# Convolution and pooling mixer followed by a routed 32-expert MoE

A Trainium2 kernel in Tile, and a series of changes to it. Each change is traced through the code, then its result is given.

The kernel normalises the input, projects it, and forms convolution and windowed-pooling channels that are kept in `ysp`; a Python `Background` object interleaves that side work with the matmuls. An output projection with residual and normalisation fills `h1d`, and a router writes per-expert token entries into `tabd`. The MoE part walks 32 positions, whose blocks after the first come from `BLOCKS` through `PERM`: weights are streamed into `erp`, `rap` and two `XG` tiles, split into high and low `F32R` parts, and multiplied into six PSUM banks. Rows are gathered into five `XG` tiles, transposed into `xtp` tiles, and scattered to `yd`, from which the last loop forms the output. Tile derives the semaphores from the order of reads and writes in the code, and pool slots limit how far loads run ahead.

## The inputs

The reference program's inputs, by name, type and shape:

~~~text
x: float32 [1, 1024, 2048]
meta_tokens: float32 [16, 2048]
ln_in_g: float32 [2048]
ln_in_b: float32 [2048]
w_in: float32 [1, 2048, 3072]
b_in: float32 [1, 3072]
conv_w: float32 [1, 31, 1, 1024]
conv_b: float32 [1, 1024]
conv_ln_g: float32 [1, 1024]
conv_ln_b: float32 [1, 1024]
pool_w: float32 [1, 4, 256, 256]
pool_b: float32 [1, 4, 256]
pool_scale: float32 [1, 1024]
w_out: float32 [1, 2048, 2048]
b_out: float32 [1, 2048]
ln_mix_g: float32 [1, 2048]
ln_mix_b: float32 [1, 2048]
router_group_w: float32 [1, 2048, 4]
router_group_b: float32 [1, 4]
router_expert_w: float32 [1, 2048, 32]
router_expert_b: float32 [1, 32]
w_gate: float32 [1, 32, 2048, 512]
w_up: float32 [1, 32, 2048, 512]
w_down: float32 [1, 32, 512, 2048]
ln_ffn_g: float32 [1, 2048]
ln_ffn_b: float32 [1, 2048]
~~~

## The kernel

This version passes the check below. Parts that the changes do not touch are left out, as marked.

~~~python
from collections import deque
from contextlib import ExitStack
import numpy as np
import concourse.bass as bass
import concourse.tile as tile
from concourse import mybir
from concourse._compat import with_exitstack
F32 = mybir.dt.float32
F32R = mybir.dt.float32r
BF = mybir.dt.bfloat16
I32 = mybir.dt.int32
U32 = mybir.dt.uint32
AF = mybir.ActivationFunctionType
OP = mybir.AluOpType
AX = mybir.AxisListType
D = 2048
SEQ = 1024
NM = 16
L = SEQ + NM
CC = 1024
TAPS = 31
WINDOWS = (2, 4, 8, 16)
NE = 32
EPG = 8
NG = 4
HID = 512
ALPHA = 2.0 ** 0.25
EPS = 1e-5
P = 128
PIECES = ((0, 256), (256, 528), (528, 1040))
SEGS = (((0, 256, 16),), ((256, 272, 0), (272, 528, 272)), ((528, 1040, 528),))
PTAPS = 8
NT = 14
NT2 = 2
LDVE = (3,)
CI = (2, 0, 1, 3, 4, 5, 6, 7, 8)
NRAW = 10
NER = 8
NRB = 6
NXG = 5
NOV = 48
YL, YS = 6, 4
RLN, RSN = 3, 6
PM = 9.0
PW1 = 36.0
FT = (4.0, 6.0, 8.0, 10.0)
LOOK = 4
POOL_LO = 4
BLOCKS = ([((False, 0, 128), (False, 128, 96)), ((False, 0, 128), (True, 128, 64)), ((False, 0, 128), (True, 128, 32))]
          + [((False, 0, 128),)] * 4 + [((False, 0, 96),)] * 7 + [((True, 0, 64),)] * 5
          + [((True, 0, 48),)] * 3 + [((True, 0, 32),)] * 9)
_BIG = [4, 3, 5, 1, 6, 7, 8, 0, 9, 10, 11, 2, 12, 13]
PERM = [31]
for _i in range(17):
    PERM += [14 + _i] + _BIG[_i:_i + 1]
TGS = ((0, 3), (3, 6), (6, 8))
NONE = 1 << 20
@with_exitstack
def trunk_kernel(ctx, tc, xcat, gin, bin_, grow, brow, w_in, b_in, conv_w, conv_b, cln_g, cln_b,
# ... lines 60 to 63 left out
    def fr(ap):
        return ap.bitcast(F32)
    def bc(ap_row, off, n, parts=P):
        return bass.AP(tensor=ap_row.tensor, offset=ap_row.offset + off, ap=[[0, parts], [1, n]])
    cst = ctx.enter_context(tc.tile_pool(name="cst", bufs=1))
    sm = ctx.enter_context(tc.tile_pool(name="sm", bufs=2))
    dr = ctx.enter_context(tc.tile_pool(name="dr", bufs=1, space=bass.MemoryType.DRAM))
    ps = ctx.enter_context(tc.tile_pool(name="ps", bufs=6, space=bass.MemoryType.PSUM))
    def mm():
        return ps.tile([P, 512], F32, name="mm", tag="mm")
    def ms():
        return ps.tile([P, 512], F32, name="ms", tag="ms", bufs=2)
    convd = dr.tile([8, P, SEQ], F32, name="convd")
    ysp = dr.tile([16, P, SEQ], F32, name="ysp")
    browd = dr.tile([P, 16], F32, name="browd")
    h1d = dr.tile([SEQ, D], F32, name="h1d")
    tabd = dr.tile([(SEQ + P) * NE, 4], I32, name="tabd")
    yd = dr.tile([2 * SEQ, D], F32, name="yd")
    left = ExitStack()
    stream = left.enter_context(tc.tile_pool(name="stream", bufs=3))
    tp = left.enter_context(tc.tile_pool(name="tp", bufs=NT))
    lp = left.enter_context(tc.tile_pool(name="lp", bufs=3))
    mxs = ExitStack()
    mx = mxs.enter_context(tc.tile_pool(name="mx", bufs=1))
    right = ExitStack()
    hp = right.enter_context(tc.tile_pool(name="hp", bufs=1, side="right"))
    class Background:
        def __init__(self):
            self.q, self.late, self.now, self.credit = deque(), [], 0, 0.0
        def add(self, cost, f, *a):
            self.q.append((cost, f, a))
        def after(self, n, f, *a):
            self.late.append((self.now + n, f, a))
        def tick(self, gain, dt=5.2):
            self.now += dt
            while True:
# ... lines 100 to 115 left out
        def advance(self):
            if self.late:
                x = min(self.late, key=lambda x: x[0])
                self.late.remove(x)
                x[1](*x[2])
            else:
                self.force()
        def flush(self):
            while self.q or self.late:
                self.advance()
    bg = Background()
    topen, more = {}, []
    def tt(shape, dt=F32):
        while True:
            if len(topen) < NT:
                t = tp.tile(shape, dt, name="t", tag="t")
                topen[id(t)] = t
                return t
            if more and len(more) < 1 + NT2 and int(np.prod(shape[1:])) <= 512:
                t = more[0].tile(shape, dt, name="t", tag="t")
                more.append(t)
                return t
            bg.advance()
    def done(*ts):
        for t in ts:
            if topen.pop(id(t), None) is None:
                more[1:] = [x for x in more[1:] if x is not t]
    def col(src, n, name):
        t = cst.tile([P, n], F32, name=name)
        CL.append((t, src))
        return t
    CL = []
    XT = {}
    hh, hl = [], []
    for q in range(3):
        hh.append(hp.tile([P, 4, L], F32R, name=f"hh{q}"))
        hl.append(hp.tile([P, 4, L], F32R, name=f"hl{q}"))
    xs_ = ExitStack()
    xsp = xs_.enter_context(tc.tile_pool(name="xsp", bufs=1, side="right"))
    LQ = deque((i, c) for i in range(3, 9) for c in range(4))
    def ln_load(i, cs=range(4)):
        r0, n = (0, NM) if i == 0 else (NM + (i - 1) * P, P)
        src = xcat[r0:r0 + n].rearrange("t (c f) -> t c f", c=4)
        if i in (1, 2):
            t = xsp.tile([P, 4, 512], F32, name=f"x{i}")
# ... lines 161 to 163 left out
        if i == 0:
            lt = [lp.tile([P, 14 + L], F32, name="l", tag="l") for _ in range(2)]
# ... lines 166 to 170 left out
    def ln_pump():
        while LQ and len(topen) < NT:
            i, c = LQ.popleft()
            ln_load(i, (c,))
    ln_load(1)
    ln_load(2)
    ident = cst.tile([P, P], F32, name="ident")
    jp = cst.tile([P, P], I32, name="jp")
    nc.gpsimd.iota(jp, pattern=[[1, P]], base=0, channel_multiplier=-1)
    nc.vector.tensor_scalar(ident, jp, 0.0, None, op0=OP.is_equal)
    epst = cst.tile([P, 1], F32, name="epst")
# ... lines 182 to 185 left out
    cwt = mx.tile([P, 8, TAPS], F32, name="cwt")
# ... lines 187 to 192 left out
    xstat = cst.tile([P, 2, 9], F32, name="xstat")
    xars = cst.tile([P, 2, 9], F32, name="xars")
    invc = mx.tile([P, P], F32, name="invc")
    nc.gpsimd.memset(invc, 1.0 / CC)
    def aggr_ops(sts, mean, rs):
        m = len(sts)
        mv = sm.tile([P, m, 2], F32, name=f"mv{m}", tag=f"mv{m}")
        ve, nv, y2 = (sm.tile([P, m], F32, name=f"{x}{m}", tag=f"{x}{m}") for x in ("ve", "nv", "y2"))
        gi = sm.tile([P, m], I32, name=f"gi{m}", tag=f"gi{m}")
        v, var = nc.vector, mv[:, :, 1]
        ops = []
        def add(f, *a, **k):
            ops.append(lambda: f(*a, **k))
# ... lines 206 to 222 left out
    def aggr(sts, mean, rs):
        for f in aggr_ops(sts, mean, rs):
            f()
    LST = {}
    def ln_stats(i):
        n = NM if i == 0 else P
        LST[i] = (sm.tile([P, 4, 6], F32, name="st", tag="st", bufs=4), n)
        for c in range(4):
            nc.vector.bn_stats(out=LST[i][0][:n, c, :], in_=XT[i][c][:n])
    def ln_aggr(tiles):
        c0, c1 = CI[tiles[0]], CI[tiles[-1]] + 1
        aggr([LST[i] for i in tiles], xstat[:, 0, c0:c1], xstat[:, 1, c0:c1])
# ... lines 235 to 240 left out
    conv_acc = [mx.tile([P, 512], F32, name=f"cacc{h}") for h in range(2)]
    conv_mean = [mx.tile([P, 512], F32, name=f"cmean{h}") for h in range(2)]
    ltmp = conv_acc + conv_mean
    lcount = [0]
    def ln_block(tiles, k0, kn):
        ln_evac(tiles, k0, kn, ln_turn(tiles, k0, kn, ms()))
# ... lines 247 to 283 left out
    class Stream:
# ... lines 285 to 289 left out
        def load(self, last):
            while self.nr <= min(last, len(self.srcs) - 1):
                t = stream.tile([P, 1024], F32, name="raw", tag="raw")
# ... lines 293 to 295 left out
        def at(self, j, pop=True):
            while self.ns < min(j + self.sl + 1, 2 * len(self.srcs)):
                self.load(self.ns // 2 + self.rl)
                s = self.ns
                src = self.raws[s // 2][:, (s % 2) * 512:(s % 2 + 1) * 512]
                pool = self.pools[s % len(self.pools)]
                h = pool.tile([P, 512], F32R, name="whi", tag="whi")
                l = pool.tile([P, 512], F32R, name="wlo", tag="wlo")
                nc.scalar.activation(h, src, AF.Copy)
                self.lo(s).tensor_tensor(l, src, fr(h), op=OP.subtract)
                self.hl[s] = (h, l)
                self.ns += 1
            return self.hl.pop(j) if pop else None
    lopen = []
    def ltile():
# ... lines 311 to 313 left out
        return lp.tile([P, 14 + L], F32, name="l", tag="l"), lopen[-1]
# ... lines 315 to 317 left out
    UORD = [6, 7, 4, 5, 2, 3, 0, 1]
# ... lines 319 to 322 left out
    PB = {}
    VT = {}
# ... lines 325 to 350 left out
    def conv_pool_add(a, t):
        nc.gpsimd.tensor_tensor(a, a, t, op=OP.add)
        done(t)
# ... lines 354 to 398 left out
    MB, RB_, SQ = {}, {}, {}
# ... lines 400 to 404 left out
    def cln_load(c, h):
        x_ = tt([P, 512])
        nc.sync.dma_start(x_, convd[c, :, h * 512:(h + 1) * 512])
        return x_
    def cln_sq(c, h):
        x_ = cln_load(c, h)
        def s1_():
            nc.vector.tensor_tensor(x_, x_, MB[h], op=OP.subtract)
            bg.after(4.0, s2_)
# ... lines 414 to 455 left out
        def s2_():
            nc.scalar.activation(x_, x_, AF.Silu, scale=clg[:, c:c + 1], bias=clb[:, c:c + 1])
            bg.after(4.0, s3_)
# ... lines 459 to 469 left out
    PW, DT = {}, {}
    ydone = set()
    def pool_weights(g):
        raw = tt([P, 2, 256])
        nc.sync.dma_start(raw, pool_w[g])
        h_ = tt([P, 2, 256], F32R)
        l_ = tt([P, 2, 256], F32R)
        nc.scalar.activation(h_, raw, AF.Copy)
        nc.vector.tensor_tensor(l_, raw, fr(h_), op=OP.subtract)
        done(raw)
        PW[g] = (h_, l_)
    def u_done(uc):
        u, VT["u", uc, "open"] = ltile()
        for p_, segs in enumerate(SEGS):
            b0 = PIECES[p_][0]
            for c0, c1, t0 in segs:
                nc.scalar.activation(u[:, t0:t0 + c1 - c0], PB[16 + uc, p_][:, c0 - b0:c1 - b0],
                                     AF.Identity, bias=bin_t[:, 16 + uc:17 + uc])
        VT["u", uc] = u
        if uc % 2:
            g = uc // 2
            if g:
                bg.add(0.6, pool_weights, g)
            for h in range(2):
                for kk in range(2):
                    if g or h == 0:
                        bg.add(0.6 * (g + 3), pool_window, g, kk, h)
                    else:
                        bg.after(PW1 + 4.0 * kk, pool_window, g, kk, h)
    def pool_window(g, kk, h):
        u = VT["u", 2 * g + kk]
        w = WINDOWS[g]
        t0 = NM + 512 * h
        src, base, span = u, 0, 1
        while span < w:
            need = t0 - (w - 2 * span)
            s_ = tt([P, 528])
            n = t0 + 512 - need
            nc.vector.tensor_tensor(s_[:, :n], src[:, need - base:need - base + n],
                                    src[:, need - base - span:need - base - span + n], op=OP.add)
            if src is not u:
                done(src)
            src, base, span = s_, need, 2 * span
        nc.vector.scalar_tensor_tensor(src[:, :512], src[:, :512], 1.0 / w, u[:, t0:t0 + 512],
                                       op0=OP.mult, op1=OP.subtract)
        dh = tt([P, 512], F32R)
        dl = tt([P, 512], F32R)
        nc.scalar.activation(dh, src[:, :512], AF.Copy)
        DT[g, kk, h] = (dh, dl)
        def s2_():
            nc.vector.tensor_tensor(dl, src[:, :512], fr(dh), op=OP.subtract)
            done(src)
            if kk:
                bg.after(6.0 if g else PM, pool_mm, g, 0, h)
                bg.after(9.0 if g else PM + 3, pool_mm, g, 1, h)
        bg.after(4.0, s2_)
        if h:
            VT["u", 2 * g + kk, "open"][0] = True
    def pool_mm(g, e, h):
        wh, wl = PW[g]
        p_ = mm()
        for kk in range(2):
            dh, dl = DT[g, kk, h]
            es = slice(e * P, (e + 1) * P)
            nc.tensor.matmul(p_, wh[:, kk, es], dh, start=kk == 0, stop=False)
            nc.tensor.matmul(p_, wh[:, kk, es], dl, start=False, stop=False)
# ... lines 536 to 550 left out
    PAIRS = ((1, 2), (0, 3, 4), (5, 6), (7, 8))
    GROUPS = [[(2 * g, 2) for g in range(8)], [(g, 1) for g in range(16)],
              [(2 * g, 2) for g in range(8)], [(2 * g, 2) for g in range(8)]]
    def ln_step(n, g):
        if n == 0:
            ln_evac(PAIRS[0], *GROUPS[0][g], T0[g])
        else:
            ln_block(PAIRS[n], *GROUPS[n][g])
            ln_pump()
        f = g * 8 // len(GROUPS[n])
        if (g + 1) * 8 % len(GROUPS[n]) or n + 1 == len(PAIRS):
            return
        nx = PAIRS[n + 1]
        if f == 0:
            ln_stats(nx[-2])
        elif f == 2:
            if nx[0] == 0:
                ln_stats(0)
            ln_stats(nx[-1])
        elif f == 4:
            ln_aggr(nx)
        elif f in (5, 6, 7):
            for c in ((0,), (1,), (2, 3))[f - 5]:
                ln_scale(nx, c)
# ... lines 575 to 590 left out
    for g in range(8):
        if g % 2 == 0:
            ln_scale((1, 2), g // 2)
        T0.append(ln_turn((1, 2), 2 * g, 2, mm() if g < 6 else ms()))
    s1.at(0, pop=False)
    xs_.close()
    hp3 = right.enter_context(tc.tile_pool(name="hp3", bufs=1, side="right", reuse_waits="tile"))
    hh.append(hp3.tile([P, 4, L], F32R, name="hh3"))
    hl.append(hp3.tile([P, 4, L], F32R, name="hl3"))
    for g in range(8):
        ln_step(0, g)
    ln_q = deque((n, g) for n in range(1, 4) for g in range(len(GROUPS[n])))
    s2 = Stream([w_out[dc, kp] for _ in TGS for dc in range(4) for kp in (0, 1, 2, 3, 7, 6, 5, 4)],
                2, 1, lambda s_: (nc.gpsimd if s_ % 4 == 1 else nc.vector))
    def y_need(k, t1):
        for h in range(2):
            if h * 512 < t1:
                while (k, h) not in ydone:
                    bg.advance()
    KORD = [0, 1, 2, 3, 4, 5, 6, 7, 14, 15, 12, 13, 10, 11, 8, 9]
    YR = {}
    def y_load(g, k):
        t0, t1 = TGS[g][0] * P, TGS[g][1] * P
        y_need(k, t1)
        r = tt([P, t1 - t0])
        nc.sync.dma_start(r, ysp[k, :, t0:t1])
        YR[g, k] = r
    j = 0
    for pi, (c, pcs) in enumerate(order):
# ... lines 620 to 623 left out
        for q in range(4):
            wh, wl = s1.at(j)
            for kk in range(4):
# ... lines 627 to 633 left out
                for p_ in pcs:
                    a0, a1 = PIECES[p_]
                    o = PB[c, p_][:, :a1 - a0]
                    nc.tensor.matmul(o, wl[:, ks], hh[q][:, kk, a0:a1], start=False, stop=k == 15)
            j += 1
            if ln_q and (pi > 0 or q > 0) and pi < 4:
                for _ in range(2):
                    if ln_q and ln_q[0][0] <= pi // 2 * 2 + 1:
                        ln_step(*ln_q.popleft())
            if pi + 1 == len(order) and q == 1:
                for k in range(8):
                    y_need(k, SEQ)
                pool_weights(0)
                for k in KORD[:YL]:
                    y_load(0, k)
                s2.at(0, pop=False)
            if q < 3:
                bg.tick(5.1 * len(pcs) / 3)
        if pi + 1 == len(order):
            break
        if pcs[-1] == 2:
# ... lines 655 to 661 left out
    if stop == "p1":
        u_done(UORD[-1])
        bg.flush()
        with ExitStack() as e_:
            b_ = e_.enter_context(tc.tile_pool(name="dbgp", bufs=1))
            for k in range(16):
                for h in range(2):
                    t_ = tt([P, 512])
                    nc.sync.dma_start(t_, ysp[k, :, h * 512:(h + 1) * 512])
                    nc.sync.dma_start(dbg["y"][k, :, h * 512:(h + 1) * 512], t_)
                    done(t_)
        right.close()
        mxs.close()
        left.close()
        return
    nc.vector.tensor_scalar(xars[:, 0], xstat[:, 1, :], ALPHA, None, op0=OP.mult)
    nc.vector.scalar_tensor_tensor(xars[:, 1], xstat[:, 0, :], -1.0, xars[:, 0], op0=OP.mult, op1=OP.mult)
    right.close()
    mxs.close()
    rs2, rs3 = ExitStack(), ExitStack()
    raws0 = {}
    rt = rs3.enter_context(tc.tile_pool(name="rt", bufs=1, side="right", reuse_waits="tile"))
    ordt = rt.tile([P, 32], I32, name="ordt")
    ovb = rt.tile([P, NOV], I32, name="ovb")
    ove = rt.tile([P, NOV], I32, name="ove")
    cnt, key, sk, eio = (rt.tile([P, 32], F32, name=n_) for n_ in ("cnt", "key", "sk", "eio"))
    nc.gpsimd.iota(eio, pattern=[[1, 32]], base=1, channel_multiplier=0, allow_small_or_imprecise_dtypes=True)
    novt = rt.tile([P, 1], I32, name="novt")
    erp = rs3.enter_context(tc.tile_pool(name="erp", bufs=NER, side="right", reuse_waits="tile"))
    ya = rs2.enter_context(tc.tile_pool(name="ya", bufs=1, side="right", reuse_waits="tile"))
    YT = {q: tuple(ya.tile([P, 4, 384], F32R, name=f"y{s_}{q}") for s_ in "hl") for q in (2, 3, 1, 0)}
    st2 = rs2.enter_context(tc.tile_pool(name="st2", bufs=3, side="right", reuse_waits="tile"))
    s2.pools, s2.sl = (stream, st2), 5
    rc = left.enter_context(tc.tile_pool(name="rc", bufs=1, reuse_waits="tile"))
    sm2 = left.enter_context(tc.tile_pool(name="sm2", bufs=2, reuse_waits="tile"))
    def er_tile():
        return erp.tile([P, 2048], F32, name="er", tag="er")
    def y_split(g, k):
        q, kq = divmod(k, 4)
        r = YR.pop((g, k))
        n = r.shape[-1]
        yh, yl = YT[q]
        nc.scalar.activation(yh[:, kq, :n], r, AF.Copy)
        nc.vector.tensor_tensor(yl[:, kq, :n], r, fr(yh[:, kq, :n]), op=OP.subtract)
        done(r)
    T2, ST2 = {}, {}
    S2 = [er_tile() for _ in range(8)]
    more.append(left.enter_context(tc.tile_pool(name="tp2", bufs=NT2, reuse_waits="tile")))
    def resid_load(g, dc):
        gp, bp = tt([P, 512]), tt([P, 512])
        nc.sync.dma_start(gp, bc(grow, dc * 512, 512))
        nc.sync.dma_start(bp, bass.AP(tensor=browd.tensor, offset=browd.offset + dc * 512,
                                      ap=[[0, P], [1, 512]]))
        for ti in range(*TGS[g]):
            x_ = tt([P, 512])
            nc.sync.dma_start(x_, xcat[NM + ti * P:NM + (ti + 1) * P, dc * 512:(dc + 1) * 512])
            T2[ti] = (x_, gp, bp)
    def resid(ti, step):
        x_, gp, bp = T2[ti]
        if step == 0:
            nc.scalar.activation(x_, x_, AF.Identity, bias=xars[:, 1, CI[1 + ti]:CI[1 + ti] + 1],
                                 scale=xars[:, 0, CI[1 + ti]:CI[1 + ti] + 1])
        elif step == 1:
            nc.vector.tensor_tensor(x_, x_, gp, op=OP.mult)
        else:
            nc.gpsimd.tensor_tensor(x_, x_, bp, op=OP.add)
            if ti + 1 in (3, 6, 8):
                done(gp, bp)
    STORED = [False] * 8
    def out_piece(ti, dc, p_):
        if dc == 0:
            ST2[ti] = sm2.tile([P, 4, 6], F32, name="st2", tag="st2", bufs=6)
# ... lines 734 to 740 left out
    def sml(shape, name, dt=F32):
        n = shape[0]
        t = sm2.tile([P, max(n, 3)] + list(shape[1:]), dt, name=name, tag=name, bufs=1)
        return t[:, :n]
    MS, GM, LG = {}, {}, {}
    READY, ROUTED = [0, 0, 0], [False] * 3
    TR, RT = ms(), ms()
# ... lines 748 to 766 left out
        def s1_():
            nc.vector.tensor_tensor(sl, sl, gm, op=OP.mult)
            bg.after(1.5, s2_)
# ... lines 770 to 776 left out
    def h1_store(ti):
        nc.scalar.dma_start(h1d[ti * P:(ti + 1) * P, :], S2[ti])
        STORED[ti] = True
    def h1_transpose(g, ti, q, p_=None):
        p_ = TR if p_ is None else p_
        for kk in range(4):
# ... lines 783 to 807 left out
    def ready(g):
        READY[g] += 1
        if READY[g] == 2 and g < 2:
            bg.after(2.5, route, g)
    def route(g):
        r = route_steps(g)
        def go():
            if next(r, 0) is None:
                bg.after(2.5 if g == 0 else 4.0, go)
# ... lines 817 to 902 left out
    SC, OB, HELD = [], {}, []
    spacer = rc.tile([1, 1], F32, name="spacer")
    wrt = rc.tile([P, 16, 40], F32, name="wrt")
    c12 = rc.tile([P, 2, 40], F32, name="c12")
    zt = rc.tile([1, P], F32, name="zt")
    iot = rc.tile([P, 32], F32, name="iot")
    oacc = rc.tile([P, 32], BF, name="oacc")
    tri = rc.tile([P, P], BF, name="tri")
    ones_b = rc.tile([P, P], BF, name="ones_b")
    ent = rc.tile([P, 8, 2, 4], I32, name="ent")
    def router_setup():
        nc.sync.dma_start(wrt, wr)
        nc.vector.memset(zt, 0.0)
        lgc, lbc, rbt, t2 = (sml([1, n], x)[:, 0] for n, x in ((16, "lgc"), (16, "lbc"), (40, "rbt"), (40, "t2")))
        nc.sync.dma_start(lgc, lmg_c)
        nc.sync.dma_start(lbc, lmb_c)
        nc.sync.dma_start(rbt, bc(rb, 0, 40))
        ones = tt([P, P])
        nc.vector.memset(ones, 1.0)
        def fold(src, dst, h_):
            w_ = tt([P, 8, 40])
            ks = slice(8 * h_, 8 * h_ + 8)
            nc.vector.tensor_tensor(w_, wrt[:, ks], src[:, ks, None].to_broadcast([P, 8, 40]), op=OP.mult)
            nc.vector.tensor_reduce(out=t2 if h_ else dst, in_=w_.rearrange("p k e -> p e k"), axis=AX.X, op=OP.add)
            if h_:
                nc.vector.tensor_tensor(dst, dst, t2, op=OP.add)
            if src is lgc:
                nc.vector.tensor_copy(wrt[:, ks], w_)
            done(w_)
        def sums():
            cv = c12.rearrange("p a c -> p (a c)")
            nc.tensor.matmul(TR[:, :80], ones, cv, start=True, stop=True)
            nc.vector.tensor_copy(cv, TR[:, :80])
            done(ones)
            nc.vector.tensor_tensor(c12[:, 1], c12[:, 1], rbt, op=OP.add)
            nc.vector.memset(c12[:, 1, 4:8], -1.0e30)
        for i, t0 in enumerate(FT):
            bg.after(t0, fold, (lbc, lgc)[i // 2], c12[:, 1 - i // 2], i % 2)
        bg.after(FT[-1] + 2.0, sums)
        nc.gpsimd.iota(iot, pattern=[[1, 32]], base=0, channel_multiplier=0,
                       allow_small_or_imprecise_dtypes=True)
        nc.vector.tensor_scalar(tri, jp, 0.0, None, op0=OP.is_gt)
        nc.vector.memset(ones_b, 1.0)
        nc.gpsimd.memset(ent, 0)
        nc.gpsimd.iota(ent[:, :, :, 0], pattern=[[P, 8], [0, 2]], base=0, channel_multiplier=1)
        nc.gpsimd.iota(ent[:, :, :, 1], pattern=[[2 * P, 8], [1, 2]], base=0, channel_multiplier=2)
        fill = tt([P, 96, 4], I32)
        nc.gpsimd.memset(fill, 0)
        nc.gpsimd.memset(fill[:, :, :2], NONE)
        for k in range(3):
            nc.sync.dma_start(tabd.rearrange("(p a) c -> p (a c)", p=P)[:, k * 384:(k + 1) * 384],
                              fill.rearrange("p a c -> p (a c)"))
        done(fill)
    def resid_setup():
        b_, c_ = (sml([1, 16], x)[:, 0] for x in ("ba", "bb"))
        nc.sync.dma_start(b_, brow.rearrange("(p a) -> p a", p=P))
        nc.sync.dma_start(c_, bo_row.rearrange("(p a) -> p a", p=P))
        nc.vector.scalar_tensor_tensor(b_, b_, ALPHA, c_, op0=OP.mult, op1=OP.add)
        nc.sync.dma_start(browd, b_)
# ... lines 962 to 966 left out
                bg.add(0.0, mix_load, g, dc + 1)
            for ti in range(*TGS[g]):
                bg.add(0.8, mix_affine, g, ti, dc)
    for k in KORD[:YS]:
        y_split(0, k)
    u_done(UORD[-1])
    j = 0
    for g, (i0, i1) in enumerate(TGS):
        nt = i1 - i0
        for dc in range(4):
            if (g, dc) != (0, 0):
                resid_load(g, dc)
            po = [mm() for _ in range(nt)]
            for n, k in enumerate(KORD):
                if g == 0 and dc == 0:
                    if n + YL < 16:
                        y_load(0, KORD[n + YL])
                    if n + YS < 16:
                        y_split(0, KORD[n + YS])
                    if n == 2:
                        resid_setup()
                    if n == RLN:
                        resid_load(g, dc)
                    if n == RSN:
                        router_setup()
                wh, wl = s2.at(j)
                j += 1
                yh, yl = YT[k // 4]
                kq = k % 4
                for t_ in range(nt):
                    a_, b_ = yh[:, kq, t_ * P:(t_ + 1) * P], yl[:, kq, t_ * P:(t_ + 1) * P]
                    nc.tensor.matmul(po[t_], a_, wh, start=n == 0, stop=False)
                    nc.tensor.matmul(po[t_], a_, wl, start=False, stop=False)
                    nc.tensor.matmul(po[t_], b_, wh, start=False, stop=n == 15)
                for t_ in range(nt):
                    nr = n - (6 if g or dc else RLN + 3) - t_
                    if nr in (0, 2, 4):
                        resid(i0 + t_, nr // 2)
                if dc == 3 and g < 2:
                    y_load(g + 1, KORD[n])
                    if n >= 3:
                        y_split(g + 1, KORD[n - 3])
                if g and dc == 0 and n < 3:
                    y_split(g, KORD[13 + n])
                if n % 8 == 5 and len(raws0) < NRB and STORED[len(raws0)]:
                    u = len(raws0)
                    raws0[u] = er_tile()
                    nc.sync.dma_start(raws0[u], w_gu[0, u])
                if (g, dc, n) == (2, 3, 12):
# ... lines 1016 to 1027 left out
    HT = []
# ... lines 1029 to 1042 left out
    def h1_part(ti, c0, c1):
        cs = slice(c0 * 512, c1 * 512)
        nc.scalar.dma_start(h1d[ti * P:(ti + 1) * P, cs], S2[ti][:, cs])
# ... lines 1046 to 1075 left out
    cps = ms()
    nc.tensor.matmul(cps[:, :32], ones_b, oacc, start=True, stop=False)
    for t in range(2):
        nc.tensor.matmul(cps[:, :32], ones_b, OB[2][:, t], start=False, stop=t == 1)
    left.close()
    moe = ExitStack()
    xgs = ExitStack()
    xgp = xgs.enter_context(tc.tile_pool(name="xgp", bufs=1, reuse_waits="tile"))
    pool = lambda n_, b_: moe.enter_context(tc.tile_pool(name=n_, bufs=b_, reuse_waits="tile"))
    hbp = pool("hbp", 2)
    hlp = pool("hlp", 4)
    xtp = pool("xtp", 4)
    rap = pool("rap", NRAW - NER)
    enp = pool("enp", 11)
    ovp = pool("ovp", 1)
    tabv = tabd.rearrange("(r e) c -> r e c", e=NE)
    XG = {i: xgp.tile([P, D], F32, name=f"xg{i}") for i in (3, 4, 0, 1, 2)}
    PB6 = [mm() for _ in range(6)]
    EID = {}
    SPE = [mybir.EngineType.SP]
    def eid_of(p):
        if p not in EID:
            if p == 0:
                EID[p] = 0
# ... lines 1100 to 1107 left out
    def rap_tile():
        return rap.tile([P, 2048], F32, name="er", tag="er")
# ... lines 1110 to 1113 left out
    def split(t, s_, lo):
        src = t[:, s_ * 1024:(s_ + 1) * 1024]
        h = hlp.tile([P, 1024], F32R, name="eh", tag="eh")
        l = hlp.tile([P, 1024], F32R, name="el", tag="el")
        nc.scalar.activation(h, src, AF.Copy)
        lo.tensor_tensor(l, src, fr(h), op=OP.subtract)
        return h, l
    def ent_load(e, start, n):
        t = enp.tile([P, 4], I32, name="en", tag="en")
# ... lines 1123 to 1130 left out
    def scatter(en, xg, n):
        nc.gpsimd.indirect_dma_start(out=yd, out_offset=bass.IndirectOffsetOnAxis(ap=en[:n, 1:2], axis=0),
                                     in_=xg[:n], in_offset=None, bounds_check=2 * SEQ - 1, oob_is_err=False)
    def overflow_list():
        cov = [b[-1][1] + b[-1][2] for b in BLOCKS]
        se, fl, ov = (ovp.tile(s_, F32, name=n_) for s_, n_ in (([P, 32], "se"), ([P, 8, 32], "fl"), ([P, NOV], "ov")))
        t32 = ovp.tile([P, 32], F32, name="t32")
        nc.vector.memset(se, float(cov[30]))
        for r in range(1, 31):
            if cov[r] != cov[r - 1]:
                nc.vector.tensor_scalar(t32, key, sk[:, r - 1:r], float(cov[r - 1] - cov[r]), op0=OP.is_ge, op1=OP.mult)
                nc.vector.tensor_tensor(se, se, t32, op=OP.add)
                yield
        nc.vector.memset(se[:, 0:1], float(P))
        for b in range(8):
            nc.vector.tensor_scalar(fl[:, b, :], se, 128.0 * b, None, op0=OP.add)
            nc.vector.tensor_tensor(t32, cnt, fl[:, b, :], op=OP.is_gt)
            nc.vector.scalar_tensor_tensor(fl[:, b, :], fl[:, b, :], 32.0, eio, op0=OP.mult, op1=OP.add)
            nc.vector.tensor_tensor(fl[:, b, :], fl[:, b, :], t32, op=OP.mult)
            yield
        fv = fl.rearrange("p b e -> p (b e)")
        for r in range(NOV // 8):
            nc.vector.max(out=ov[:, 8 * r:8 * r + 8], in_=fv)
            if r + 1 < NOV // 8:
                nc.vector.match_replace(out=fv, in_to_replace=ov[:, 8 * r:8 * r + 8], in_values=fv, imm_value=0.0)
            yield
        nf = ovp.tile([P, NOV], F32, name="nf")
        n1 = ovp.tile([P, 1], F32, name="n1")
        nc.vector.tensor_scalar(nf, ov, 0.0, None, op0=OP.is_gt)
        nc.vector.tensor_reduce(out=n1, in_=nf, axis=AX.X, op=OP.add)
        nc.vector.tensor_copy(novt, n1)
        nc.vector.tensor_scalar(ov, ov, -1.0, 0.0, op0=OP.add, op1=OP.max)
        nc.vector.tensor_copy(ove, ov)
        nc.vector.tensor_scalar(ovb, ove, 5, None, op0=OP.arith_shift_right)
        nc.vector.tensor_scalar(ove, ove, 31, None, op0=OP.bitwise_and)
    class Block:
        def __init__(self, packed, start, n):
            self.packed, self.start, self.n = packed, start, n
            self.m = 64 if packed else P
        def x_alloc(self):
            self.xt = [xtp.tile([P, 16, P], F32R, name="xt", tag="xt") for _ in range(1 if self.packed else 2)]
        def x_quad(self, q):
            p_ = ms()
            m, nk = self.m, 512 // self.m
            for kk in range(nk):
                k = nk * q + kk
                nc.tensor.transpose(p_[:, kk * m:(kk + 1) * m], self.xg[:m, k * P:(k + 1) * P], ident[:m, :m])
            pv = p_.rearrange("p (k n) -> p k n", k=nk)
            ks = slice(nk * q, nk * q + nk)
            xh = self.xt[0][:, ks, :m]
            xl = self.xt[0][:, ks, m:] if self.packed else self.xt[1][:, ks, :]
            nc.scalar.activation(xh, pv, AF.Copy)
            nc.vector.tensor_tensor(xl, pv, fr(xh), op=OP.subtract)
        def gu(self, k, wh, wl):
            a_, st, sp_ = self.xt[0][:, k, :], k == 0, k == 15
            for i in range(2):
                ws = slice(i * 512, (i + 1) * 512)
                nc.tensor.matmul(self.gb[i], a_, wh[:, ws], start=st, stop=False)
                nc.tensor.matmul(self.gb[i], a_, wl[:, ws], start=False, stop=sp_ and self.packed)
            if not self.packed:
                for i in range(2):
                    nc.tensor.matmul(self.gb[i], self.xt[1][:, k, :], wh[:, i * 512:(i + 1) * 512],
                                     start=False, stop=sp_)
        def hidden(self):
            m = self.m
            g_, u_ = self.gb
            sg = self.sg = hbp.tile([P, 512], F32, name="sg", tag="sg")
            if self.packed:
                ul = hbp.tile([P, 512], F32, name="dt", tag="dt")
                nc.scalar.activation(sg[:m], g_[m:], AF.Copy)
                nc.scalar.activation(ul[:m], u_[m:], AF.Copy)
                yield
                nc.vector.tensor_tensor(sg[:m], sg[:m], g_[:m], op=OP.add)
                nc.vector.tensor_tensor(ul[:m], ul[:m], u_[:m], op=OP.add)
                nc.scalar.activation(sg[:m], sg[:m], AF.Silu)
                yield
                nc.vector.tensor_tensor(sg[:m], sg[:m], ul[:m], op=OP.mult)
            else:
                nc.scalar.activation(sg, g_, AF.Silu)
                yield
                nc.vector.tensor_tensor(sg, sg, u_, op=OP.mult)
            yield
            p_ = ms()
            for k in range(4):
                nc.tensor.transpose(p_[:, k * m:(k + 1) * m], sg[:m, k * P:(k + 1) * P], ident[:m, :m])
            self.ht = [hbp.tile([P, 512], F32R, name=f"ht{s_}", tag=f"ht{s_}") for s_ in "hl"]
            hth, htl = (t[:, :4 * m] for t in self.ht)
            nc.scalar.activation(hth, p_[:, :4 * m], AF.Copy)
            nc.vector.tensor_tensor(htl, p_[:, :4 * m], fr(hth), op=OP.subtract)
        def down(self, pd, half, wh, wl):
            m = self.m
            for i in range(2):
                k = 2 * half + i
                ks, ws = slice(k * m, (k + 1) * m), slice(i * 512, (i + 1) * 512)
                nc.tensor.matmul(pd[:m], self.ht[0][:, ks], wh[:, ws], start=k == 0, stop=False)
                nc.tensor.matmul(pd[:m], self.ht[0][:, ks], wl[:, ws], start=False, stop=False)
                nc.tensor.matmul(pd[:m], self.ht[1][:, ks], wh[:, ws], start=False, stop=k == 3)
        def y_out(self, pd, dc):
            m = self.m
            t = hbp.tile([P, 512], F32, name="dt", tag="dt")
# ... lines 1231 to 1233 left out
    POS = [[Block(*b) for b in (((False, 0, P),) if p == 0 else BLOCKS[PERM[p]])] for p in range(NE)]
    ALL = [(p, b) for p in range(NE) for b in POS[p]]
    FIN = [(len(ALL) - 1 - d) % NXG for d in (4, 3)]
# ... lines 1237 to 1239 left out
    def ents(upto):
        while next_ent[0] < min(upto, len(ALL)):
            p, b = ALL[next_ent[0]]
            b.en = ent_load(eid_of(p), b.start, b.m)
            next_ent[0] += 1
    def gathers(upto):
        while next_gather[0] < min(upto, len(ALL)):
            b = ALL[next_gather[0]][1]
            gather(b.en, b.xg, b.n)
            next_gather[0] += 1
    def tiles_of(p):
        return sum(1 if b.packed else 2 for b in POS[p])
    def ahead(p):
        if p < 1 or p + 1 >= NE or len(POS[p]) + len(POS[p + 1]) > 2:
            return 0
        return LOOK if p + 2 < NE else 16
    steps = []
    for p in range(NE):
        steps += [("G", p, k) for k in range(ahead(p - 1), 16)]
        steps += [("G", p + 1, k) for k in range(ahead(p))]
        steps += [("D", p, k) for k in range(8)]
    units = []
    for kind, p, k in steps[::2]:
        units.append((p, k // 2 + (8 if kind == "D" else 0)))
    raws, hls = {}, {}
    slots = []
    nsplit = [0]
    def load_next(slot):
        u = len(slots)
        p, uu = units[u]
        raws[u] = raw_load(slot, eid_of(p), uu)
        slots.append(slot)
    def feed(s_):
        while nsplit[0] <= min(s_, len(steps) - 1):
            n = nsplit[0]
            u, half = divmod(n, 2)
            hls[n] = split(raws[u], half, nc.gpsimd if n % POOL_LO == 1 and n > 3 else nc.vector)
            if half:
                raws.pop(u)
                if slots[u] is not None and len(slots) < len(units):
                    load_next(slots[u])
            nsplit[0] += 1
    def x_early(p):
        if p + 1 == NE or tiles_of(p) + tiles_of(p + 1) > 4:
            return []
        return [(b, q) for b in POS[p + 1] for q in range(2 if b.packed else 4)]
    for u in range(12):
        if u in raws0:
            raws[u] = raws0.pop(u)
            slots.append(er_tile)
        elif u < NRB:
            load_next(er_tile)
    for _ in range(NRAW - NER):
        load_next(rap_tile)
    for m in (3, 4):
        load_next(lambda m=m: XG[m])
        slots[-1] = None
    nc.gpsimd.memset(XG[0], 0.0)
    ents(1)
    gathers(1)
    kio = ovp.tile([P, 32], F32, name="kio")
    nc.gpsimd.iota(kio, pattern=[[-1, 32]], base=31, channel_multiplier=0, allow_small_or_imprecise_dtypes=True)
    kw = ovp.tile([P, 32], F32, name="kw")
    nc.vector.tensor_copy(cnt, cps[:, :32])
# ... lines 1304 to 1310 left out
    nc.vector.tensor_copy(ordt, sk)
    nc.vector.tensor_scalar(ordt, ordt, 31, 31, op0=OP.bitwise_and, op1=OP.bitwise_xor)
    ents(NXG)
    for _ in range(NER - NRB):
        load_next(er_tile)
    feed(3)
    for b in POS[0]:
        b.x_alloc()
        for q in range(4):
            b.x_quad(q)
    def first_rows(ms_):
        for m in ms_:
            nc.gpsimd.memset(XG[m], 0.0)
            gathers(m + 1)
    first_rows((1, 2))
    chain = deque()
    todo = deque()
    npd, ngb, ndone = [0], [0], [0]
    def x_next():
        b, q = todo.popleft()
        if q == 0:
            b.x_alloc()
        b.x_quad(q)
    def quads(p):
        return [(b, q) for b in POS[p] for q in range(2 if b.packed else 4)]
    rest = overflow_list()
    for n, (kind, p, k) in enumerate(steps):
        feed(n + 3)
        if n == 17:
            first_rows((3, 4))
        wh, wl = hls.pop(n)
        if kind == "G":
            if k == 0:
                for b in POS[p]:
                    b.gb = PB6[2 * (ngb[0] % 2):][:2]
                    ngb[0] += 1
                ents(ndone[0] + NXG + 4)
            if k == min(ahead(p - 1), LOOK) + 2 and x_early(p):
                todo.extend(quads(p + 1))
            for b in POS[p]:
                b.gu(k, wh, wl)
            if k == 15:
                while todo:
                    x_next()
                chain.extend((p, b.hidden()) for b in POS[p])
                if p + 1 < NE and not x_early(p):
                    todo.extend(quads(p + 1))
        else:
            if k == 0:
                live = [c for c in chain if c[0] == p]
                while live:
                    live = [c for c in live if next(c[1], 0) is None]
                while chain and chain[0][0] == p:
                    chain.popleft()
            if k % 2 == 0:
                for b in POS[p]:
                    b.pd = PB6[4 + npd[0] % 2] if ahead(p) else PB6[(4 + npd[0]) % 6]
                    npd[0] += 1
            for b in POS[p]:
                b.down(b.pd, k % 2, wh, wl)
            if k % 2:
                for b in POS[p]:
                    b.y_out(b.pd, k // 2)
            if k == 7:
                gathers(ndone[0] + NXG)
                ndone[0] += len(POS[p])
                for b in POS[p]:
                    scatter(b.en, b.xg, b.n)
        if chain and k != 15 and next(chain[0][1], 0) is not None:
# ... lines 1380 to 1421 left out
    yp = fin.enter_context(tc.tile_pool(name="yp", bufs=8, reuse_waits="tile"))
    fs = fin.enter_context(tc.tile_pool(name="fs", bufs=4, reuse_waits="tile"))
    fg, fb = XG[FIN[0]], XG[FIN[1]]
    yv = yd.rearrange("(t k) d -> t k d", k=2)
    Y = {}
    for i in range(8):
        for hf in range(2):
            Y[i, hf] = yp.tile([P, 2, D // 2], F32, name="yy", tag=f"yy{hf}")
            nc.sync.dma_start(Y[i, hf], yv[i * P:(i + 1) * P, :, hf * (D // 2):(hf + 1) * (D // 2)])
    def piece(i, c):
        return Y[i, c // 2][:, :, (c % 2) * 512:(c % 2 + 1) * 512]
# ... lines 1433 to 1436 left out
    RS = {}
    def stat_ops(i):
        st = fs.tile([P, 4, 6], F32, name="fst", tag="fst")
        rs = RS[i] = fs.tile([P, 3], F32, name="frs", tag="frs")
# ... lines 1441 to 1445 left out
    def out_ops(i):
# ... lines 1447 to 1450 left out
        for c in range(4):
            s_, cs = piece(i, c)[:, 0], slice(c * 512, (c + 1) * 512)
            eng = nc.vector if c % 2 or i == 7 else nc.gpsimd
            def mul(s_=s_, cs=cs):
                nc.vector.tensor_tensor(s_, s_, fg[:, cs], op=OP.mult)
            def add(s_=s_, cs=cs, eng=eng, c=c):
                eng.tensor_tensor(s_, s_, fb[:, cs], op=OP.add)
                if c % 2:
                    nc.scalar.dma_start(out[0, i * P:(i + 1) * P, (c // 2) * 1024:(c // 2 + 1) * 1024],
                                        Y[i, c // 2][:, 0])
# ... lines 1461 to 1477 left out
_OUT = ((1, SEQ, D), "float32")
def pack(i):
    f = np.ascontiguousarray
    def cols(a, n):
        return f(np.reshape(a, (n, P)).T)
# ... lines 1483 to 1508 left out
_ORDER = ["xcat", "gin", "bin_", "grow", "brow", "w_in", "b_in", "conv_w", "conv_b", "cln_g", "cln_b",
          "pool_w", "pool_b", "pool_s", "w_out", "bo_row", "lmg_c", "lmb_c", "lm_g", "lm_b", "wr", "rb", "w_gu", "w_dn",
          "lf_g", "lf_b"]
def kernel(**inputs):
# ... lines 1513 to 1517 left out
    for name in _ORDER:
        a = packed[name]
        arrays[f"in_{name}_dram"] = a
        args.append(nc.dram_tensor(f"in_{name}_dram", a.shape, mybir.dt.from_np(a.dtype),
                                   kind="ExternalInput").ap())
    args.append(nc.dram_tensor("out_0_dram", _OUT[0], F32, kind="ExternalOutput").ap())
# ... lines 1524 to 1528 left out
~~~

## The check

Each version is built for the chip and then run in the instruction-level simulator with its race detector on. The run must end, and the outputs must be finite and agree with the reference within bounds. A version can fail by a data race (a PSUM bank conflict among them), a semaphore race, a deadlock, NaN or inf, wrong values, a read of memory that it has not written, or a refusal by the build. The simulator fills memory that was never written with NaN and refuses most reads of bytes that still belong to an earlier tile. Tile gives a tile its slot at its first write; tiles of one tag take their slots in the order in which the code first writes them, while other ready work may be reordered; a deadlock over slots is found when the kernel is built.

## Change 1, to the kernel above

This one passes the check and is taken as given; a later change starts from it.

~~~diff
--- before.py
+++ after.py
@@ -919,16 +919,17 @@
         nc.sync.dma_start(rbt, bc(rb, 0, 40))
         ones = tt([P, P])
         nc.vector.memset(ones, 1.0)
-        def fold(src, dst, h_):
-            w_ = tt([P, 8, 40])
-            ks = slice(8 * h_, 8 * h_ + 8)
-            nc.vector.tensor_tensor(w_, wrt[:, ks], src[:, ks, None].to_broadcast([P, 8, 40]), op=OP.mult)
-            nc.vector.tensor_reduce(out=t2 if h_ else dst, in_=w_.rearrange("p k e -> p e k"), axis=AX.X, op=OP.add)
-            if h_:
-                nc.vector.tensor_tensor(dst, dst, t2, op=OP.add)
-            if src is lgc:
-                nc.vector.tensor_copy(wrt[:, ks], w_)
-            done(w_)
+        def fold(src, dst):
+            for h_ in range(2):
+                w_ = tt([P, 8, 40])
+                ks = slice(8 * h_, 8 * h_ + 8)
+                nc.vector.tensor_tensor(w_, wrt[:, ks], src[:, ks, None].to_broadcast([P, 8, 40]), op=OP.mult)
+                nc.vector.tensor_reduce(out=t2 if h_ else dst, in_=w_.rearrange("p k e -> p e k"), axis=AX.X, op=OP.add)
+                if h_:
+                    nc.vector.tensor_tensor(dst, dst, t2, op=OP.add)
+                if src is lgc:
+                    nc.vector.tensor_copy(wrt[:, ks], w_)
+                done(w_)
         def sums():
             cv = c12.rearrange("p a c -> p (a c)")
             nc.tensor.matmul(TR[:, :80], ones, cv, start=True, stop=True)
@@ -936,9 +937,9 @@
             done(ones)
             nc.vector.tensor_tensor(c12[:, 1], c12[:, 1], rbt, op=OP.add)
             nc.vector.memset(c12[:, 1, 4:8], -1.0e30)
-        for i, t0 in enumerate(FT):
-            bg.after(t0, fold, (lbc, lgc)[i // 2], c12[:, 1 - i // 2], i % 2)
-        bg.after(FT[-1] + 2.0, sums)
+        bg.after(4.0, fold, lbc, c12[:, 1])
+        bg.after(8.0, fold, lgc, c12[:, 0])
+        bg.after(14.0, sums)
         nc.gpsimd.iota(iot, pattern=[[1, 32]], base=0, channel_multiplier=0,
                        allow_small_or_imprecise_dtypes=True)
         nc.vector.tensor_scalar(tri, jp, 0.0, None, op0=OP.is_gt)
@@ -948,7 +949,7 @@
         nc.gpsimd.iota(ent[:, :, :, 1], pattern=[[2 * P, 8], [1, 2]], base=0, channel_multiplier=2)
         fill = tt([P, 96, 4], I32)
         nc.gpsimd.memset(fill, 0)
-        nc.gpsimd.memset(fill[:, :, :2], NONE)
+        nc.gpsimd.memset(fill[:, :, 1], NONE)
         for k in range(3):
             nc.sync.dma_start(tabd.rearrange("(p a) c -> p (a c)", p=P)[:, k * 384:(k + 1) * 384],
                               fill.rearrange("p a c -> p (a c)"))
~~~

## Change 2, to the kernel above

~~~diff
--- before.py
+++ after.py
@@ -45,7 +45,7 @@
 PW1 = 36.0
 FT = (4.0, 6.0, 8.0, 10.0)
 LOOK = 4
-POOL_LO = 4
+POOL_LO = {"G": (6, 10, 14), "D": (1,)}
 BLOCKS = ([((False, 0, 128), (False, 128, 96)), ((False, 0, 128), (True, 128, 64)), ((False, 0, 128), (True, 128, 32))]
           + [((False, 0, 128),)] * 4 + [((False, 0, 96),)] * 7 + [((True, 0, 64),)] * 5
           + [((True, 0, 48),)] * 3 + [((True, 0, 32),)] * 9)
@@ -1250,7 +1250,7 @@
     def tiles_of(p):
         return sum(1 if b.packed else 2 for b in POS[p])
     def ahead(p):
-        if p < 1 or p + 1 >= NE or len(POS[p]) + len(POS[p + 1]) > 2:
+        if p < 1 or p + 1 >= NE or len(POS[p]) + len(POS[p + 1]) > 3:
             return 0
         return LOOK if p + 2 < NE else 16
     steps = []
@@ -1273,16 +1273,20 @@
         while nsplit[0] <= min(s_, len(steps) - 1):
             n = nsplit[0]
             u, half = divmod(n, 2)
-            hls[n] = split(raws[u], half, nc.gpsimd if n % POOL_LO == 1 and n > 3 else nc.vector)
+            kind, p, k = steps[n]
+            hls[n] = split(raws[u], half, nc.gpsimd if n > 3 and k in POOL_LO[kind] else nc.vector)
             if half:
                 raws.pop(u)
                 if slots[u] is not None and len(slots) < len(units):
                     load_next(slots[u])
             nsplit[0] += 1
     def x_early(p):
-        if p + 1 == NE or tiles_of(p) + tiles_of(p + 1) > 4:
-            return []
-        return [(b, q) for b in POS[p + 1] for q in range(2 if b.packed else 4)]
+        n, e = tiles_of(p), []
+        for b in POS[p + 1] if p + 1 < NE else []:
+            n += 1 if b.packed else 2
+            if n <= 4:
+                e.append(b)
+        return e
     for u in range(12):
         if u in raws0:
             raws[u] = raws0.pop(u)
@@ -1325,14 +1329,14 @@
     first_rows((1, 2))
     chain = deque()
     todo = deque()
-    npd, ngb, ndone = [0], [0], [0]
+    ngb, ndone = [0], [0]
     def x_next():
         b, q = todo.popleft()
         if q == 0:
             b.x_alloc()
         b.x_quad(q)
-    def quads(p):
-        return [(b, q) for b in POS[p] for q in range(2 if b.packed else 4)]
+    def quads(bs):
+        return [(b, q) for b in bs for q in range(2 if b.packed else 4)]
     rest = overflow_list()
     for n, (kind, p, k) in enumerate(steps):
         feed(n + 3)
@@ -1342,19 +1346,21 @@
         if kind == "G":
             if k == 0:
                 for b in POS[p]:
-                    b.gb = PB6[2 * (ngb[0] % 2):][:2]
+                    b.gb = PB6[2 * (ngb[0] % 3):][:2]
                     ngb[0] += 1
                 ents(ndone[0] + NXG + 4)
-            if k == min(ahead(p - 1), LOOK) + 2 and x_early(p):
-                todo.extend(quads(p + 1))
+            if k == min(ahead(p - 1), LOOK) + 2:
+                todo.extend(quads(x_early(p)))
             for b in POS[p]:
                 b.gu(k, wh, wl)
             if k == 15:
                 while todo:
                     x_next()
                 chain.extend((p, b.hidden()) for b in POS[p])
-                if p + 1 < NE and not x_early(p):
-                    todo.extend(quads(p + 1))
+                if p + 1 < NE:
+                    todo.extend(quads(b for b in POS[p + 1] if b not in x_early(p)))
+                while todo and ahead(p):
+                    x_next()
         else:
             if k == 0:
                 live = [c for c in chain if c[0] == p]
@@ -1364,8 +1370,7 @@
                     chain.popleft()
             if k % 2 == 0:
                 for b in POS[p]:
-                    b.pd = PB6[4 + npd[0] % 2] if ahead(p) else PB6[(4 + npd[0]) % 6]
-                    npd[0] += 1
+                    b.pd = b.gb[k // 2 % 2]
             for b in POS[p]:
                 b.down(b.pd, k % 2, wh, wl)
             if k % 2:
~~~

The change rotates `gb` over three PSUM pairs, puts `pd` in the block's own `gb`, widens `ahead` and `x_early`, and picks the `split` engine by step. Two things are to be checked: whether `hidden` has read a block's `gb` before `down` overwrites it, with no other live block on that pair, and whether each `xt` is filled before `gu` reads it within `xtp`'s four slots.

At `D` with `k == 0`, the `while live` loop runs every `hidden` of position `p` to its end before `b.down` is issued, so all reads of `gb` precede the `start` matmul and Tile orders that write behind them. `pd` alternates `gb[0]` and `gb[1]`, and `y_out` at odd `k` reads a bank before its next use. Two-block positions are 8, 16 and 24, so `p` and `p + 1` hold at most three blocks, one per pair; `G` of `p + 2` starts after `D` of `p`.

`xtp` has four slots, and `x_early` admits a block only while the tiles of `p` and those admitted total at most 4. Two cases exceed it: the second block of position 16 (1 + 2 + 2) and position 17 (4 + 1). Those enter `todo` at `k == 15`, after the last `b.gu` of `p`, so the slots they need have readers already issued. `ahead` is 4 for 15 and 16, so `while todo and ahead(p)` fills them before the next `gu`. Early blocks are drained at the same `k`.

Verdict: it passes the check.

Result: the version passed the check.

## Change 3, on top of change 1

This one passes the check and is taken as given; a later change starts from it.

~~~diff
--- before.py
+++ after.py
@@ -31,7 +31,6 @@
 SEGS = (((0, 256, 16),), ((256, 272, 0), (272, 528, 272)), ((528, 1040, 528),))
 PTAPS = 8
 NT = 14
-NT2 = 2
 LDVE = (3,)
 CI = (2, 0, 1, 3, 4, 5, 6, 7, 8)
 NRAW = 10
@@ -39,11 +38,6 @@
 NRB = 6
 NXG = 5
 NOV = 48
-YL, YS = 6, 4
-RLN, RSN = 3, 6
-PM = 9.0
-PW1 = 36.0
-FT = (4.0, 6.0, 8.0, 10.0)
 LOOK = 4
 POOL_LO = 4
 BLOCKS = ([((False, 0, 128), (False, 128, 96)), ((False, 0, 128), (True, 128, 64)), ((False, 0, 128), (True, 128, 32))]
@@ -124,22 +118,16 @@
             while self.q or self.late:
                 self.advance()
     bg = Background()
-    topen, more = {}, []
+    topen = {}
     def tt(shape, dt=F32):
-        while True:
-            if len(topen) < NT:
-                t = tp.tile(shape, dt, name="t", tag="t")
-                topen[id(t)] = t
-                return t
-            if more and len(more) < 1 + NT2 and int(np.prod(shape[1:])) <= 512:
-                t = more[0].tile(shape, dt, name="t", tag="t")
-                more.append(t)
-                return t
+        while len(topen) >= NT:
             bg.advance()
+        t = tp.tile(shape, dt, name="t", tag="t")
+        topen[id(t)] = t
+        return t
     def done(*ts):
         for t in ts:
-            if topen.pop(id(t), None) is None:
-                more[1:] = [x for x in more[1:] if x is not t]
+            topen.pop(id(t))
     def col(src, n, name):
         t = cst.tile([P, n], F32, name=name)
         CL.append((t, src))
@@ -488,14 +476,10 @@
         VT["u", uc] = u
         if uc % 2:
             g = uc // 2
-            if g:
-                bg.add(0.6, pool_weights, g)
+            bg.add(0.6, pool_weights, g)
             for h in range(2):
                 for kk in range(2):
-                    if g or h == 0:
-                        bg.add(0.6 * (g + 3), pool_window, g, kk, h)
-                    else:
-                        bg.after(PW1 + 4.0 * kk, pool_window, g, kk, h)
+                    bg.add(0.6 * (g + 3), pool_window, g, kk, h)
     def pool_window(g, kk, h):
         u = VT["u", 2 * g + kk]
         w = WINDOWS[g]
@@ -520,8 +504,8 @@
             nc.vector.tensor_tensor(dl, src[:, :512], fr(dh), op=OP.subtract)
             done(src)
             if kk:
-                bg.after(6.0 if g else PM, pool_mm, g, 0, h)
-                bg.after(9.0 if g else PM + 3, pool_mm, g, 1, h)
+                bg.after(6.0, pool_mm, g, 0, h)
+                bg.after(9.0, pool_mm, g, 1, h)
         bg.after(4.0, s2_)
         if h:
             VT["u", 2 * g + kk, "open"][0] = True
@@ -601,14 +585,14 @@
         ln_step(0, g)
     ln_q = deque((n, g) for n in range(1, 4) for g in range(len(GROUPS[n])))
     s2 = Stream([w_out[dc, kp] for _ in TGS for dc in range(4) for kp in (0, 1, 2, 3, 7, 6, 5, 4)],
-                2, 1, lambda s_: (nc.gpsimd if s_ % 4 == 1 else nc.vector))
+                2, 2, lambda s_: (nc.gpsimd if s_ % 4 == 1 else nc.vector))
     def y_need(k, t1):
         for h in range(2):
             if h * 512 < t1:
                 while (k, h) not in ydone:
                     bg.advance()
     KORD = [0, 1, 2, 3, 4, 5, 6, 7, 14, 15, 12, 13, 10, 11, 8, 9]
-    YR = {}
+    YT, YR = {}, {}
     def y_load(g, k):
         t0, t1 = TGS[g][0] * P, TGS[g][1] * P
         y_need(k, t1)
@@ -643,8 +627,7 @@
             if pi + 1 == len(order) and q == 1:
                 for k in range(8):
                     y_need(k, SEQ)
-                pool_weights(0)
-                for k in KORD[:YL]:
+                for k in KORD[:3]:
                     y_load(0, k)
                 s2.at(0, pop=False)
             if q < 3:
@@ -698,6 +681,8 @@
         return erp.tile([P, 2048], F32, name="er", tag="er")
     def y_split(g, k):
         q, kq = divmod(k, 4)
+        if q not in YT:
+            YT[q] = tuple(ya.tile([P, 4, 384], F32R, name=f"y{s_}{q}") for s_ in "hl")
         r = YR.pop((g, k))
         n = r.shape[-1]
         yh, yl = YT[q]
@@ -706,7 +691,6 @@
         done(r)
     T2, ST2 = {}, {}
     S2 = [er_tile() for _ in range(8)]
-    more.append(left.enter_context(tc.tile_pool(name="tp2", bufs=NT2, reuse_waits="tile")))
     def resid_load(g, dc):
         gp, bp = tt([P, 512]), tt([P, 512])
         nc.sync.dma_start(gp, bc(grow, dc * 512, 512))
@@ -949,7 +933,7 @@
         nc.gpsimd.iota(ent[:, :, :, 1], pattern=[[2 * P, 8], [1, 2]], base=0, channel_multiplier=2)
         fill = tt([P, 96, 4], I32)
         nc.gpsimd.memset(fill, 0)
-        nc.gpsimd.memset(fill[:, :, 1], NONE)
+        nc.gpsimd.memset(fill[:, :, :2], NONE)
         for k in range(3):
             nc.sync.dma_start(tabd.rearrange("(p a) c -> p (a c)", p=P)[:, k * 384:(k + 1) * 384],
                               fill.rearrange("p a c -> p (a c)"))
@@ -968,8 +952,8 @@
                 bg.add(0.0, mix_load, g, dc + 1)
             for ti in range(*TGS[g]):
                 bg.add(0.8, mix_affine, g, ti, dc)
-    for k in KORD[:YS]:
-        y_split(0, k)
+    y_split(0, KORD[0])
+    y_split(0, KORD[1])
     u_done(UORD[-1])
     j = 0
     for g, (i0, i1) in enumerate(TGS):
@@ -980,15 +964,14 @@
             po = [mm() for _ in range(nt)]
             for n, k in enumerate(KORD):
                 if g == 0 and dc == 0:
-                    if n + YL < 16:
-                        y_load(0, KORD[n + YL])
-                    if n + YS < 16:
-                        y_split(0, KORD[n + YS])
+                    if n + 3 < 16:
+                        y_load(0, KORD[n + 3])
+                    if n + 2 < 16:
+                        y_split(0, KORD[n + 2])
                     if n == 2:
                         resid_setup()
-                    if n == RLN:
                         resid_load(g, dc)
-                    if n == RSN:
+                    if n == 6:
                         router_setup()
                 wh, wl = s2.at(j)
                 j += 1
@@ -1000,9 +983,8 @@
                     nc.tensor.matmul(po[t_], a_, wl, start=False, stop=False)
                     nc.tensor.matmul(po[t_], b_, wh, start=False, stop=n == 15)
                 for t_ in range(nt):
-                    nr = n - (6 if g or dc else RLN + 3) - t_
-                    if nr in (0, 2, 4):
-                        resid(i0 + t_, nr // 2)
+                    if n - 6 - t_ in (0, 2, 4):
+                        resid(i0 + t_, (n - 6 - t_) // 2)
                 if dc == 3 and g < 2:
                     y_load(g + 1, KORD[n])
                     if n >= 3:
@@ -1084,9 +1066,9 @@
     xgp = xgs.enter_context(tc.tile_pool(name="xgp", bufs=1, reuse_waits="tile"))
     pool = lambda n_, b_: moe.enter_context(tc.tile_pool(name=n_, bufs=b_, reuse_waits="tile"))
     hbp = pool("hbp", 2)
+    rap = pool("rap", NRAW - NER)
     hlp = pool("hlp", 4)
     xtp = pool("xtp", 4)
-    rap = pool("rap", NRAW - NER)
     enp = pool("enp", 11)
     ovp = pool("ovp", 1)
     tabv = tabd.rearrange("(r e) c -> r e c", e=NE)
~~~

## Change 4, to the kernel above

~~~diff
--- before.py
+++ after.py
@@ -1294,9 +1294,11 @@
     for m in (3, 4):
         load_next(lambda m=m: XG[m])
         slots[-1] = None
-    nc.gpsimd.memset(XG[0], 0.0)
     ents(1)
     gathers(1)
+    for _ in range(NER - NRB):
+        load_next(er_tile)
+    feed(3)
     kio = ovp.tile([P, 32], F32, name="kio")
     nc.gpsimd.iota(kio, pattern=[[-1, 32]], base=31, channel_multiplier=0, allow_small_or_imprecise_dtypes=True)
     kw = ovp.tile([P, 32], F32, name="kw")
@@ -1311,16 +1313,16 @@
     nc.vector.tensor_copy(ordt, sk)
     nc.vector.tensor_scalar(ordt, ordt, 31, 31, op0=OP.bitwise_and, op1=OP.bitwise_xor)
     ents(NXG)
-    for _ in range(NER - NRB):
-        load_next(er_tile)
-    feed(3)
     for b in POS[0]:
         b.x_alloc()
         for q in range(4):
             b.x_quad(q)
     def first_rows(ms_):
         for m in ms_:
-            nc.gpsimd.memset(XG[m], 0.0)
+            if ALL[m][1].n < P:
+                nc.gpsimd.memset(XG[m][64:], 0.0)
+                if ALL[m][1].n < 64:
+                    nc.gpsimd.memset(XG[m][:64], 0.0)
             gathers(m + 1)
     first_rows((1, 2))
     chain = deque()
~~~

The change drops the zeroing of `XG[0]`, limits `first_rows` zeroing to blocks shorter than `P`, and moves the last `er_tile` loads and `feed(3)` ahead of the ordering work. Two things are to be checked: whether every row of `XG` that `x_quad` reads has been written when its `tabd` entry is `NONE`, and whether the earlier `er_tile` loads get `erp` slots without a circular wait.

`fill[:, :, :2]` puts `NONE` in column 0 as well, so an unused entry names none of the 1024 rows of `h1d`. Block 0 has `n` equal to `P` and `XG[0]` has lost its memset, so an expert with fewer than 128 tokens leaves rows without a writer. `b.x_quad(q)` stands later in the code and waits for the gather, but that wait puts nothing into those rows.

`erp` has 8 slots, first held by `S2`. Six units reuse them through `raws0` or `load_next`, and the two moved loads take the remaining two, whose users stand earlier, so no wait closes on itself. With two `rap` and two `XG` loads, 12 units are loaded. Position 0 has 16 + 8 = 24 steps, so these are exactly its units, with `EID[p] = 0`.

`feed(3)` then splits steps 0 to 3. After step 1 it calls `load_next(slots[u])`, which is unit 12, from step 24: ("G", 1, 0). `eid_of(1)` needs the sorted expert in `ordt`, but `nc.vector.tensor_copy(ordt, sk)` now stands below. The read has no earlier writer to wait for and meets bytes left by the closed right-side pools.

Verdict: it reads memory that it has not written, or goes out of bounds.

Result: the version read memory that it had not written, or went out of bounds.

~~~text
RuntimeError: Attempt to read data for sbuf tensor ordt_6282 (id: 678) accessed memory that's potentially conflicting with
  - hl2_94 (line 152, id: 11)
~~~

## Change 5, on top of change 3

~~~diff
--- before.py
+++ after.py
@@ -661,6 +661,7 @@
     nc.vector.scalar_tensor_tensor(xars[:, 1], xstat[:, 0, :], -1.0, xars[:, 0], op0=OP.mult, op1=OP.mult)
     right.close()
     mxs.close()
+    ya = left.enter_context(tc.tile_pool(name="ya", bufs=1, reuse_waits="tile"))
     rs2, rs3 = ExitStack(), ExitStack()
     raws0 = {}
     rt = rs3.enter_context(tc.tile_pool(name="rt", bufs=1, side="right", reuse_waits="tile"))
@@ -671,8 +672,6 @@
     nc.gpsimd.iota(eio, pattern=[[1, 32]], base=1, channel_multiplier=0, allow_small_or_imprecise_dtypes=True)
     novt = rt.tile([P, 1], I32, name="novt")
     erp = rs3.enter_context(tc.tile_pool(name="erp", bufs=NER, side="right", reuse_waits="tile"))
-    ya = rs2.enter_context(tc.tile_pool(name="ya", bufs=1, side="right", reuse_waits="tile"))
-    YT = {q: tuple(ya.tile([P, 4, 384], F32R, name=f"y{s_}{q}") for s_ in "hl") for q in (2, 3, 1, 0)}
     st2 = rs2.enter_context(tc.tile_pool(name="st2", bufs=3, side="right", reuse_waits="tile"))
     s2.pools, s2.sl = (stream, st2), 5
     rc = left.enter_context(tc.tile_pool(name="rc", bufs=1, reuse_waits="tile"))
@@ -933,7 +932,7 @@
         nc.gpsimd.iota(ent[:, :, :, 1], pattern=[[2 * P, 8], [1, 2]], base=0, channel_multiplier=2)
         fill = tt([P, 96, 4], I32)
         nc.gpsimd.memset(fill, 0)
-        nc.gpsimd.memset(fill[:, :, :2], NONE)
+        nc.gpsimd.memset(fill[:, :, 1], NONE)
         for k in range(3):
             nc.sync.dma_start(tabd.rearrange("(p a) c -> p (a c)", p=P)[:, k * 384:(k + 1) * 384],
                               fill.rearrange("p a c -> p (a c)"))
@@ -1256,7 +1255,7 @@
         while nsplit[0] <= min(s_, len(steps) - 1):
             n = nsplit[0]
             u, half = divmod(n, 2)
-            hls[n] = split(raws[u], half, nc.gpsimd if n % POOL_LO == 1 and n > 3 else nc.vector)
+            hls[n] = split(raws[u], half, nc.gpsimd if n % POOL_LO == 1 else nc.vector)
             if half:
                 raws.pop(u)
                 if slots[u] is not None and len(slots) < len(units):
@@ -1277,9 +1276,11 @@
     for m in (3, 4):
         load_next(lambda m=m: XG[m])
         slots[-1] = None
-    nc.gpsimd.memset(XG[0], 0.0)
     ents(1)
     gathers(1)
+    for _ in range(NER - NRB):
+        load_next(er_tile)
+    feed(3)
     kio = ovp.tile([P, 32], F32, name="kio")
     nc.gpsimd.iota(kio, pattern=[[-1, 32]], base=31, channel_multiplier=0, allow_small_or_imprecise_dtypes=True)
     kw = ovp.tile([P, 32], F32, name="kw")
@@ -1294,16 +1295,16 @@
     nc.vector.tensor_copy(ordt, sk)
     nc.vector.tensor_scalar(ordt, ordt, 31, 31, op0=OP.bitwise_and, op1=OP.bitwise_xor)
     ents(NXG)
-    for _ in range(NER - NRB):
-        load_next(er_tile)
-    feed(3)
     for b in POS[0]:
         b.x_alloc()
         for q in range(4):
             b.x_quad(q)
     def first_rows(ms_):
         for m in ms_:
-            nc.gpsimd.memset(XG[m], 0.0)
+            if ALL[m][1].n < P:
+                nc.gpsimd.memset(XG[m][64:], 0.0)
+                if ALL[m][1].n < 64:
+                    nc.gpsimd.memset(XG[m][:64], 0.0)
             gathers(m + 1)
     first_rows((1, 2))
     chain = deque()
~~~

The change moves `ya` to the left side, sets only column 1 of `fill` to `NONE`, reduces the `XG` zeroing, and issues `er_tile` loads and `feed(3)` earlier. Two things are to be checked: whether `ya` fits on the left and its tiles wait for every earlier user of those bytes, and whether `gather` and the remaining memsets write every `XG` row that `x_quad` reads.

Each `ya` tile is 4 * 384 * 4 = 6144 bytes, eight of them 48 KiB per partition. The same 48 KiB leave the right side, so the sum of both sides in the output loop is unchanged. `ya` opens after `mxs.close()` with `reuse_waits="tile"`, and `if q not in YT` makes each pair once. That place holds.

Column 0 of `fill` is 0, a valid row, so every gathered row is written. Blocks 0, 2 and 4 have `n` of 128; blocks 1 and 3 have 64, `x_quad` reads only `self.xg[:m, ...]` with `m` of 64, and the memset covers `[64:]`. That place holds too.

The moved `feed(3)` decides. Before it, 6 + 2 + 2 + 2 = 12 units are loaded, and position 0 has 24 steps, hence units 0 to 11. When step 1 is split, `load_next(slots[u])` issues unit 12, which belongs to ("G", 1, 0). `eid_of(1)` takes its expert from `ordt`, whose first write, `nc.vector.tensor_copy(ordt, sk)`, comes later in the code. Tile has no write to order the read behind, so it reads reused bytes that `ordt` has not yet filled.

Verdict: it reads memory that it has not written, or goes out of bounds.

Result: the version read memory that it had not written, or went out of bounds.

~~~text
RuntimeError: Attempt to read data for sbuf tensor ordt_6279 (id: 675) accessed memory that's potentially conflicting with
  - hl2_94 (line 140, id: 11)
~~~
